# A change to a kernel

A Trainium2 kernel in raw Bass for eight cores. Each change is traced through the code before it is run; then its result is given, and at the end why.

## The inputs

From the reference program:

~~~python
D_MODEL = 2048
BATCH = 4
SEQ = 2048
DEPTH = 1
DEC_BATCH = 128
DEC_SEQ = 8
CHUNK = 128
A_WIDTH = 1024
A_GROUPS = 4
A_GROUP_DIM = A_WIDTH // A_GROUPS
B_WIDTH = 1024
CONV_W = 3
N_MEM = 256
X_HEADS = 4
X_HEAD_DIM = D_MODEL // X_HEADS
D_FF = 4 * D_MODEL
EPS = 1e-6
IN_WIDTHS = (A_WIDTH, A_WIDTH, B_WIDTH, B_WIDTH, B_WIDTH, D_MODEL, D_MODEL)
IN_WIDTH = sum(IN_WIDTHS)
IN_SPLITS = tuple(int(s) for s in np.cumsum(IN_WIDTHS)[:-1])
def setup_inputs(seed: int = 0) -> dict:
    key = jax.random.key(seed)
    ks = jax.random.split(key, 32)
    f32 = jnp.float32
    def nrm(k, shape, scale=1.0):
        return jax.random.normal(k, shape, f32) * scale
    def gain(k, shape):
        return 1.0 + 0.1 * jax.random.normal(k, shape, f32)
    return {
        "x_prompt": nrm(ks[0], (BATCH, SEQ, D_MODEL)),
        "x_sample": nrm(ks[1], (DEC_BATCH, DEC_SEQ, D_MODEL)),
        "state_conv": nrm(ks[2], (DEPTH, DEC_BATCH, CONV_W - 1, B_WIDTH)),
        "cache_mem_k": nrm(ks[3], (DEPTH, DEC_BATCH, N_MEM, X_HEADS, X_HEAD_DIM)),
        "cache_mem_v": nrm(ks[4], (DEPTH, DEC_BATCH, N_MEM, X_HEADS, X_HEAD_DIM)),
        "mem_prompt": nrm(ks[5], (BATCH, N_MEM, D_MODEL)),
        "norm_mix_g": gain(ks[6], (DEPTH, D_MODEL)),
        "w_in": nrm(ks[7], (DEPTH, D_MODEL, IN_WIDTH), D_MODEL ** -0.5),
        "ln_v_g": gain(ks[8], (DEPTH, A_WIDTH)),
        "ln_v_b": nrm(ks[9], (DEPTH, A_WIDTH), 0.02),
        "w_spatial": nrm(ks[10], (DEPTH, A_GROUPS, CHUNK, CHUNK), CHUNK ** -0.5),
        "b_spatial": gain(ks[11], (DEPTH, A_GROUPS, CHUNK)),
        "conv_w": nrm(ks[12], (DEPTH, CONV_W, B_WIDTH), CONV_W ** -0.5),
        "w_branch_a": nrm(ks[13], (DEPTH, A_WIDTH, D_MODEL), A_WIDTH ** -0.5),
        "w_branch_b": nrm(ks[14], (DEPTH, B_WIDTH, D_MODEL), B_WIDTH ** -0.5),
        "w_mix_out": nrm(ks[15], (DEPTH, D_MODEL, D_MODEL), D_MODEL ** -0.5),
        "norm_x_g": gain(ks[16], (DEPTH, D_MODEL)),
        "norm_mem_g": gain(ks[17], (DEPTH, D_MODEL)),
        "w_q": nrm(ks[18], (DEPTH, D_MODEL, D_MODEL), D_MODEL ** -0.5),
        "w_k": nrm(ks[19], (DEPTH, D_MODEL, D_MODEL), D_MODEL ** -0.5),
        "w_v": nrm(ks[20], (DEPTH, D_MODEL, D_MODEL), D_MODEL ** -0.5),
        "w_x_out": nrm(ks[21], (DEPTH, D_MODEL, D_MODEL), D_MODEL ** -0.5),
        "norm_mlp_g": gain(ks[22], (DEPTH, D_MODEL)),
        "w_up": nrm(ks[23], (DEPTH, D_MODEL, D_FF), D_MODEL ** -0.5),
        "w_down": nrm(ks[24], (DEPTH, D_FF, D_MODEL), D_FF ** -0.5),
        "norm_final_g": gain(ks[25], (D_MODEL,)),
    }
~~~

## The kernel

This version passes the check below. Parts that the changes do not touch are left out, as marked.

~~~python
import numpy as np
from contextlib import ExitStack
import concourse.bass as bass
import concourse.mybir as mybir
from concourse.bass_utils import run_bass_kernel_spmd
F32 = mybir.dt.float32
BF16 = mybir.dt.bfloat16
AF = mybir.ActivationFunctionType
ALU = mybir.AluOpType
AX = mybir.AxisListType
NCORES = 8
P = 128
D = 2048
KC = 16
NPR = 1024
NSM = 128
TO = NPR + NSM
TX = TO + 2
NT = 3
NW = TO // NT
AW = 1024
EPS = 1e-6
OFF_U, OFF_V, OFF_B, OFF_C, OFF_XIN, OFF_GA, OFF_GB = 0, 1024, 2048, 3072, 4096, 5120, 7168
SCALE = 512 ** -0.5
NB = 3
NKV = 7
SLAB = 4096
BLK = 1024
TH = TO // 2
TQ = TH // 2
PRODS = (2, 5, 1, 4, 3, 7, 6)
V_AFTER = {"cx1": 0, "bu0": 1, "bu1": 2, "bu2": 3, "bu3": 4, "bu4": 5, "bu5": 6, "bu6": 7}
CXBU = ["cx0", "cx1"] + [n for c in range(6) for n in ("bu%d" % c, "cx%d" % (c + 2))] + ["bu6", "bu7"]
def pe_order():
    o = [("x", k) for k in range(KC)]
    for s in range(3):
        for ti in range(9):
            if s or ti >= 7:
                o.append(("v", s, ti))
            if (s, ti) == (1, 3):
                o += [("rb", 0, 0), ("rb", 0, 1)]
            if (s, ti) == (1, 5):
                o.append(("rb", 0, 2))
            if s == 2 and ti < 4:
                o.append(("ms", ti))
            if (s, ti) == (2, 7):
                o.append(("mb",))
    for n in CXBU:
        c = int(n[2])
        o += [("C", c), ("I", c)] if n[:2] == "cx" else [("B", c), ("Z", c), ("U", c)]
        if n in V_AFTER:
            o += [("V", V_AFTER[n], 0), ("V", V_AFTER[n], 1)]
    for jj in range(8):
        j = 2 * jj
        o += [("GA", j), ("GA", j + 1), ("GB", j), ("GB", j + 1), ("K", j), ("K", j + 1)]
        o += [("BA", j), ("BB", j), ("BA", j + 1), ("BB", j + 1)]
    for k in range(KC):
        o.append(("mix", k))
        if k:
            o.append(("st", 1, k - 1))
    o += [("qs",), ("st", 1, 15), ("qse",)]
    for c in range(4):
        o.append(("q", 0, c))
        o += [("k", 0, b) for b in range((0, 7, 10, 13)[c], (7, 10, 13, 16)[c])]
    o += [("sp", 0, p) for p in range(4)]
    for h in range(1, 4):
        n_vv = (0, 2, 2, 2, 2, 2, 3, 3) if h > 1 else (0, 0, 0, 4, 3, 3, 3, 3)
        o.append(("ss", h - 1))
        for i in range(8):
            o.append(("q" if i % 2 else "qa", h, i // 2))
            if i == 0:
                o.append(("ts", h - 1))
            if h == 1 and i in (1, 2):
                o.append(("tp", 0, i - 1))
            o += [("vv", h - 1, b) for b in range(sum(n_vv[:i]), sum(n_vv[:i + 1]))]
        o += [("pv", h - 1, 0), ("pv", h - 1, 1), ("sp", h, 0), ("pv", h - 1, 2), ("pv", h - 1, 3)]
        for k in range(KC):
            o += [("xo", h - 1, k), ("k", h, k)]
            if k in (3, 6, 9):
                o.append(("sp", h, k // 3))
            if k in (13, 15):
                o.append(("tp", h, (k - 13) // 2))
    o += [("ss", 3)] + [("pv", 3, c) for c in range(4)]
    for k in range(KC):
        o.append(("xp", k))
        if k == 0:
            o.append(("ts", 3))
        if k >= 2:
            o.append(("st", 2, k - 2))
        if k >= 1:
            o.append(("vv", 3, k - 1))
    o.append(("vv", 3, 15))
    o += [("xs", 0), ("xs", 1), ("st", 2, 14), ("st", 2, 15), ("sts", 2), ("up", 0, 0), ("rb", 2, 0), ("rb", 2, 1),
          ("rb", 2, 2), ("up", 0, 1)]
    o += [("up", 0, j) for j in range(2, KC)]
    for fg in range(4):
        if fg:
            o += [("up", fg, j) for j in range(KC)]
        for m in range(8):
            for i in PRODS:
                if i == 6 and fg == 3 and m:
                    o.append(("st3", m - 1))
                o.append(("dm", fg, m, i))
    o += [("st3", 7), ("rbf",)]
    return o
def act_order():
    o = [("sq", 0, k) for k in range(KC)] + [("rs", 0)]
    for s in range(3):
        for ti in range(9):
            o += [("vc", s, ti), ("vs", s, ti)]
            if (s, ti) == (1, 3):
                o += [("rbc", 0, 0), ("rbc", 0, 1)]
            if (s, ti) == (1, 5):
                o.append(("rbc", 0, 2))
            if (s, ti) in ((1, 5), (1, 7), (2, 1), (2, 3)):
                o.append(("msq", {(1, 5): 0, (1, 7): 1, (2, 1): 2, (2, 3): 3}[s, ti]))
            if (s, ti) == (2, 4):
                o.append(("mrs",))
    o += [("mbc",), ("lnsq",)] + [("vn", ti) for ti in range(9)]
    for c in range(8):
        o += [(n, c) for n in ("cs", "t0", "t0s", "pl", "pss")]
        if c:
            o += [("Vb", c - 1, 0), ("Vo", c - 1), ("Vb", c - 1, 1)]
    o += [("Vb", 7, 0), ("Vo", 7), ("Vb", 7, 1)]
    for jj in range(8):
        j = 2 * jj
        o += [("sg", j, 0), ("sg", j + 1, 0), ("sg", j, 1), ("sg", j + 1, 1)]
    for k in range(KC):
        o += [("sq", 1, k), ("xn", 1, k)]
    o.append(("rs", 1))
    o += [("stc", 0)] + [("ex", 0, t) for t in range(8)]
    for h in range(1, 4):
        o += [("sex", h - 1), ("tsc", h - 1)]
        if h == 1:
            o += [("tpc", 0, 0), ("tpc", 0, 1)]
        o += [("osc", h - 1), ("pvc", h - 1, 0), ("pvc", h - 1, 2)]
        o += [("ex", h, t) for t in range(8)] + [("tpc", h, 0), ("stc", h), ("tpc", h, 1)]
    o += [("sex", 3), ("pvc", 3, 0), ("pvc", 3, 2), ("tsc", 3)]
    for k in range(KC):
        o.append(("sq", 2, k))
        if k % 2:
            o.append(("xn", 2, k))
    o += [("osc", 3), ("sqs", 2), ("rs", 2)] + [("rbc", 2, t) for t in range(3)]
    for fg in range(4):
        o += [("us", fg, j) for j in range(KC)]
    o += [("sq", 3, k) for k in range(KC)] + [("rs", 3)]
    return o
def dve_order():
    o = [("c", i) for i in range(4)] + [("X", k) for k in range(KC)]
    o += [("rc", 0), ("dg", 0), ("dgh",), ("c", 4), ("c", 5), ("rr",)]
    o += [("mn", q) for q in range(4)] + [("mrc",), ("mdg",)]
    o += [("ln", i) for i in range(9)]
    def tiles(*ts):
        return [(n, t) for t in ts for n in (("lg", "lb") if t < 8 else ("lg", "lf", "lb"))]
    def cx(c):
        return [("t1", c), ("t1h", c)], [(n, c) for n in ("p01", "p2", "ps", "ph", "a1", "a1s", "a2", "a2s", "cr")]
    for n in CXBU:
        c = int(n[2])
        if n[:2] == "cx":
            a, b = cx(c)
            if c == 0:
                o += tiles(0, 1) + a + tiles(2, 3) + b + tiles(4)
            elif c == 1:
                o += a + tiles(5, 6) + b + tiles(7, 8)
            else:
                o += a + b
        else:
            o += [(m, c) for m in ("yb", "z01", "z2", "zr", "zs", "zrs", "ya")]
    for jj in range(8):
        j = 2 * jj
        o += [("g", j, 0), ("g", j + 1, 0), ("g", j, 1), ("g", j + 1, 1)]
        o += [("Kb", j), ("Ko", j), ("Kb", j + 1), ("Ko", j + 1)]
        o += [("ma", j), ("mc", j), ("mm", j), ("ma", j + 1), ("mc", j + 1), ("mm", j + 1)]
    o += [("r1", k) for k in range(KC)] + [("rc", 1)]
    o += [("qs",)] + [("q", 0, c) for c in range(4)]
    for p in range(4):
        o += [("mx", 0, p), ("nm", 0, p)]
    for h in range(1, 4):
        o += [("smx", h - 1), ("snm", h - 1)]
        if h == 1:
            o.append(("ri", 0))
        o += [("sri", h - 1), ("spn", h - 1)]
        if h == 1:
            o.append(("pn", 0))
        o += [("q", h, c) for c in range(4)]
        o += [("pvc", h - 1, 1), ("mx", h, 0), ("nm", h, 0), ("pvc", h - 1, 3)]
        for k in range(KC):
            o.append(("xo", h - 1, k))
            if k in (3, 6, 9):
                o += [("mx", h, k // 3), ("nm", h, k // 3)]
            if k == 11:
                o += [("ri", h), ("pn", h)]
    o += [("smx", 3), ("snm", 3), ("sri", 3), ("spn", 3), ("pvc", 3, 1), ("pvc", 3, 3)]
    for k in range(KC):
        o.append(("xp", k))
        if k % 2 == 0:
            o.append(("xn", 2, k))
    o += [("xsa", 0), ("xsa", 1), ("xns",), ("rc", 2), ("dg", 2)]
    for fg in range(4):
        for c in range(8):
            if c == 7:
                o += [("wp", fg, 0), ("w1", fg, 0)]
            o.append(("ur", fg, 2 * c))
            if c:
                o += [(n, fg, c - 1) for n in ("h1", "h2", "h3", "h4")]
            o.append(("ur", fg, 2 * c + 1))
        o += [(n, fg, 7) for n in ("h1", "h2", "h3", "h4")]
        for m in range(8):
            o += [(n, fg, m) for n in ("w3", "w4", "d2", "d5", "d1", "d4", "d3")]
            if m < 7:
                o += [("wp", fg, m + 1), ("w1", fg, m + 1)]
            o += [("d7", fg, m), ("d6", fg, m)]
            if fg == 3 and m:
                o.append(("ss", m - 1))
    o += [("ss", 7), ("rc", 3), ("dg", 3)] + [("y", k) for k in range(KC)]
    return o
def slab_order():
    o = [(("v", s), "w_vx", s, ("v", max(s - 1, 0), 8)) for s in range(4)]
    for n in CXBU:
        c = int(n[2])
        if n[:2] == "cx":
            o.append((("cx", c), "w_cx", c, ("I", c)))
        else:
            o.append((("bu", c), "w_bu", c, ("U", c)))
        if n in V_AFTER:
            s = V_AFTER[n]
            o.append((("V", s), "w_v", s, ("V", s, 1)))
    for jj in range(8):
        o += [(("GA", jj), "w_ga", jj, ("GA", 2 * jj + 1)), (("GB", jj), "w_gb", jj, ("GB", 2 * jj + 1)),
              (("K", jj), "w_k", jj, ("K", 2 * jj + 1)), (("AB", jj), "w_ab", jj, ("BB", 2 * jj + 1))]
    o += [(("mix", s), "w_mix", s, ("mix", 2 * s + 1)) for s in range(8)]
    o += [(("q", 0, i), "w_q", i, ("q", 0, 2 * i + 1)) for i in range(2)]
    for h in range(1, 4):
        o += [(("q", h, i), "w_q", 2 * h + i, ("q", h, 2 * i + 1)) for i in range(2)]
        o += [(("xo", h - 1, i), "w_xo", 2 * (h - 1) + i, ("xo", h - 1, 8 * i + 7)) for i in range(2)]
    o += [(("xo", 3, i), "w_xo", 6 + i, ("xs", 1)) for i in range(2)]
    for fg in range(4):
        o += [(("up", fg, i), "w_up", 8 * fg + i, ("up", fg, 2 * i + 1)) for i in range(8)]
        o += [(("down", fg, i), "w_down", 8 * fg + i, ("dm", fg, i, 6)) for i in range(8)]
    return o
def set_units():
    o = []
    for u in pe_order():
        n = u[0]
        if n == "C":
            o.append((u, "dve", ("t1h", u[1])))
        elif n == "I":
            o.append((u, "dve", ("ph", u[1])))
        elif n == "B":
            o.append((u, "dve", ("yb", u[1])))
        elif n == "U":
            o.append((u, "dve", ("ya", u[1])))
        elif n in ("GA", "GB"):
            o.append((u, "dve", ("g", u[1], 0 if n == "GA" else 1)))
        elif n in ("BA", "BB"):
            o.append((u, "dve", ("ma" if n == "BA" else "mc", u[1])))
        elif n == "mix":
            o.append((u, "dve", ("r1", u[1])))
        elif n == "qa" or (n == "q" and u[1] == 0):
            o.append((("q", u[1], u[2]), "dve", ("q", u[1], u[2])))
        elif n == "sp" and u[1] == 0 and u[2] != 2:
            o.append((u, "act", ("ex", 0, 2 * u[2] + 1)))
        elif n == "pv":
# ... lines 264 to 271 left out
def build_program():
    nc = bass.Bass("TRN2", target_bir_lowering=False)
    def din(name, shape):
        return nc.dram_tensor(name, list(shape), F32, kind="ExternalInput").ap()
    def dout(name, shape):
        return nc.dram_tensor(name, list(shape), F32, kind="ExternalOutput").ap()
# ... lines 278 to 282 left out
    W = {n: din(n, [cnt, P, SLAB]) for n, cnt in (
        ("w_vx", 4), ("w_cx", 8), ("w_bu", 8), ("w_ga", 8), ("w_gb", 8), ("w_ab", 8), ("w_k", 8), ("w_v", 8),
        ("w_mix", 8), ("w_q", 8), ("w_xo", 8), ("w_up", 32), ("w_down", 32))}
    gains = din("gains", [P, 5, KC])
# ... lines 287 to 296 left out
    convs_o = dout("convs", [P, 8, 16, 2])
    chunkv_o = dout("chunkv", [NSM, AW])
    PE = {n: i + 1 for i, n in enumerate(pe_order())}
    ACT = {n: i + 1 for i, n in enumerate(act_order())}
    DVE = {n: i + 1 for i, n in enumerate(dve_order())}
# ... lines 302 to 306 left out
    def slab_in(i):
        return 16 * sum(slab_slot[j] == slab_slot[i] for j in range(2, i + 1))
    def slab_before(i):
        return max(j for j in range(i) if slab_slot[j] == slab_slot[i])
    def v_number(s, ti):
        return ti - 7 if s == 0 else 2 + 9 * (s - 1) + ti
    def v_bank_reader(n):
        if n < 6:
            return ("vs", 0, n)
        m = n - 6
        return ("vs", 0, 7 + m) if m < 2 else ("vs", 1 + (m - 2) // 9, (m - 2) % 9)
# ... lines 318 to 325 left out
    with es:
        def sb(name, shape, dt=F32):
            return es.enter_context(nc.sbuf_tensor(name, list(shape), dt))
        def pst(name, shape, dt=F32):
            return es.enter_context(nc.psum_tensor(name, list(shape), dt))
        BIG = sb("BIG", [P, 16 * TX // 2 + 16 * TO // 2])
        X = BIG[:, 0:8 * TX].bitcast(BF16).rearrange("p (k t) -> p k t", k=KC)
        Y = BIG[:, 8 * TX:8 * TX + 8 * TO].bitcast(BF16).rearrange("p (k t) -> p k t", k=KC)
        R = BIG[:, 0:16 * TO].rearrange("p (k t) -> p k t", k=KC)
        Mr = sb("M", [P, 8 * TO])
        vraw = Mr[:, :].rearrange("p (i n) -> p i n", i=9)
        Mb = Mr[:, :].bitcast(BF16)
        M = Mb.rearrange("p (k t) -> p k t", k=KC)
        H = M
        Q = Mb[:, 0:4 * TO].rearrange("p (c t) -> p c t", c=4)
        O = Mb[:, 4 * TO:8 * TO].rearrange("p (c t) -> p c t", c=4)
        pn = Mb[:, 8 * TO:8 * TO + 2048].rearrange("p (t m) -> p t m", t=8)
        expf = Mr[:, 5632:7680].rearrange("p (t m) -> p t m", t=8)
        PT = Mb[:, 15360:15360 + 2 * TO].rearrange("p (a t) -> p a t", a=2)
# ... lines 345 to 356 left out
        G = Zr[:, 3204:3204 + 4 * TO].rearrange("p (q t) -> p q t", q=4)
        UW = sb("UW", [P, 4096 + 2308 + 1536 + 256])
        Ur = UW[:, 0:4096]
        mst = Ur[:, :].rearrange("p (k m) -> p k m", k=KC)
        KT = Ur[:, 0:2048].bitcast(BF16).rearrange("p (k m) -> p k m", k=KC)
        Vb = Ur[:, 2048:4096].bitcast(BF16).rearrange("p (a d) -> p a d", a=2)
        HS = UW[:, 0:12 * TH].bitcast(BF16).rearrange("p (c q t) -> p c q t", c=8, q=3)
        tu = UW[:, 12 * TH:12 * TH + TO]
        sqsm = Ur[:, 2 * TO:2 * TO + 1024].bitcast(BF16).rearrange("p (k t) -> p k t", k=KC)
        wbuf = sb("wbuf", [P, NB, SLAB], BF16)
        S = UW[:, 4096:6404]
# ... lines 368 to 378 left out
        CA = UW[:, 6404:7940]
# ... lines 380 to 409 left out
        PS = pst("PS", [P, 8, 512])
# ... lines 411 to 416 left out
        def sem(name):
            return es.enter_context(nc.semaphore(name))
        pe_unit, act_op, dve_op = sem("pe_unit"), sem("act_op"), sem("dve_op")
# ... lines 420 to 425 left out
        xr_in = [sem("xr_in%d" % k) for k in range(KC)]
        kst_out = sem("kst_out")
        chunkv_out, conv_out, y_out = sem("chunkv_out"), sem("conv_out"), sem("y_out")
        block = es.enter_context(nc.Block())
        def t3(ap):
            return ap.rearrange("p (a t) -> p a t", a=NT)
        def q2(ap):
            return ap.rearrange("p (a t) -> p a t", a=2)
        def twice(ap):
            return ap.unsqueeze(1).to_broadcast([P, 2, 2, TQ])
        def h_of(j):
            return j // 2 + 8 * (j % 2)
        def vb_of(s, ti):
            return vbank[ti] if s == 0 and ti < 7 else vbank[v_number(s, ti) % 6]
        def v_cols(s):
            return slice(0, 512) if s == 0 else slice(256 + 256 * s, 512 + 256 * s)
        def acc_of(u):
            return acc[set_at[u] % 2]
        def sp_bank(h, p):
            return mb[1][:, :] if h or p == 2 else acc_of(("sp", h, p))[:, 0, :]
        @block.sync
        def _(e):
            e.dma_start(out=gn[:, :, :], in_=gains[:, :, :]).then_inc(gn_in, 16)
            for k in range(KC):
                if k == 3:
                    e.dma_start(out=ident_f[:, :], in_=ident[:, :]).then_inc(ident_in, 16)
                if k >= 3:
                    e.wait_ge(act_op, ACT["sq", 0, k - 3])
                    e.wait_ge(dve_op, DVE["X", k - 3])
                e.dma_start(out=xs[k % 3], in_=xT[k, :, :]).then_inc(xs_in[k % 3], 16)
            e.dma_start(out=mst, in_=mem[:, :, :]).then_inc(mem_in, 16)
            for dst, src in ((cw[:, :, :], cwt[:, :, :]), (sconvT, sconv[:, :, :]),
                             (bspb.rearrange("p g t -> p (g t)").unsqueeze(1), bsp[0:1, :].partition_broadcast(P))):
                e.dma_start(out=dst, in_=src).then_inc(const_in, 16)
            e.dma_start(out=lng.unsqueeze(1), in_=lnv[0:1, :].partition_broadcast(P)).then_inc(lnv_in, 16)
            e.dma_start(out=lnb.unsqueeze(1), in_=lnv[1:2, :].partition_broadcast(P)).then_inc(lnv_in, 16)
            e.wait_ge(dve_op, DVE["lf", 8])
            e.dma_start(out=chunkv_o[:, :], in_=vraw[:, 8, :]).then_inc(chunkv_out, 16)
            for s in range(8):
                e.wait_ge(act_op, ACT["Vo", s])
                e.dma_start(out=mv_o[:, s * 256:(s + 1) * 256], in_=kst).then_inc(kst_out, 16)
            e.wait_ge(act_op, ACT["pss", 7])
            e.dma_start(out=convp_o[:, :, :], in_=pl[:, :, :]).then_inc(conv_out, 16)
            e.dma_start(out=convs_o[:, :, :, :], in_=pss).then_inc(conv_out, 16)
            for m in range(8):
                e.wait_ge(dve_op, DVE["Ko", 2 * m + 1])
                e.dma_start(out=mk_o[:, 2 * m:2 * m + 2, :],
                            in_=kst.rearrange("p (a n) -> p a n", a=2)).then_inc(kst_out, 16)
            e.wait_ge(pe_unit, PE["GB", 15])
            for k in range(8):
                e.dma_start(out=R[:, k, :], in_=xT[k, :, 0:TO]).then_inc(xr_in[k], 16)
            e.wait_ge(pe_unit, PE["BB", 15])
            for k in range(8, KC):
                e.dma_start(out=R[:, k, :], in_=xT[k, :, 0:TO]).then_inc(xr_in[k], 16)
            for k in range(KC):
                e.wait_ge(dve_op, DVE["y", k])
                e.dma_start(out=y_o[k, :, :], in_=R[:, k, :]).then_inc(y_out, 16)
            e.wait_ge(y_out, 16 * KC)
            e.wait_ge(conv_out, 32)
            e.wait_ge(chunkv_out, 16)
            e.wait_ge(kst_out, 16 * 16)
        @block.gpsimd
        def _(e):
            for i in range(4):
                if i >= 2:
                    e.wait_ge(dve_op, DVE["X", 3 * i - 5])
                e.dma_start(out=wbuf[:, i // 2, (i % 2) * 2048:(i % 2) * 2048 + 2048],
                            in_=W["w_vx"][i // 2, :, (i % 2) * 2048:(i % 2) * 2048 + 2048]).then_inc(v_in[i], 16)
            e.wait_ge(dve_op, DVE["X", 8])
            loads = []
            for i, (name, w, row, last) in enumerate(slabs):
                if i < 2:
                    continue
                need = PE[slabs[slab_before(i)][3]] if i >= NB else 0
                loads.append((need, i, "w", i))
            for i, u in enumerate(kv_units):
                need = PE[kv_units[i - NKV]] if i >= NKV else PE["mix", 0]
                loads.append((need, PE[u], u[0], i))
# ... lines 504 to 519 left out
        def _(e):
            def slab(name, nk=KC):
                i = slab_at[name]
                e.wait_ge(w_in[slab_slot[i]], slab_in(i))
                return wbuf[:, slab_slot[i], :].rearrange("p (k n) -> p k n", k=nk)
            def take_set(u):
                n = set_at[u]
                if n >= 2:
                    _, eng, op = sets[n - 2]
                    if eng == "act":
                        e.wait_ge(act_op, ACT[op])
                    else:
                        e.wait_ge(dve_op, DVE[op])
                else:
                    e.wait_ge(act_op, ACT["vs", 2, 8])
                return acc[n % 2]
            def linear(a, wb, col, src, k0=0, ks=range(KC), nk=KC, halo=False):
                for k in ks:
                    for t in range(NT):
                        w = NW + 2 if halo and t == NT - 1 else NW
                        m = e.matmul(a[:, t, 0:w], lhsT=wb[:, k0 + k, col:col + P],
                                     rhs=src[:, k0 + k, t * NW:t * NW + w], start=(k == 0), stop=(k == nk - 1))
                return m
            def stat(bank, k, tiles):
                for t in range(tiles):
                    c0 = t * P if t < 9 else TX - P
                    m = e.matmul(bank[:, t:t + 1], lhsT=sqr[:, k % 2, c0:c0 + P], rhs=ones_b[:, 0:1],
                                 start=(k == 0 and t == 0), stop=(k == KC - 1), skip_group_check=True)
                return m
            for u in pe_order():
# ... lines 550 to 563 left out
                    n = 256 if s else 512
                    if s:
                        wb = slab(("v", s + 1))
                    e.wait_ge(act_op, ACT[v_bank_reader(v_number(s, ti))])
                    for k in range(KC):
                        m = e.matmul(vb_of(s, ti)[:, 0:n], lhsT=X[:, k, ti * P:(ti + 1) * P], rhs=wb[:, k, :],
                                     start=(k == 0), stop=(k == KC - 1))
                    m.then_inc(pe_unit, 1)
                elif kind == "rb":
                    n, t = u[1], u[2]
                    if t == 0:
                        e.wait_ge(dve_op, DVE["dgh",] if n == 0 else DVE["dg", n])
                    if t == 2:
                        e.wait_ge(act_op, ACT["rbc", n, 0])
                    if n == 0 and t == 0:
                        e.wait_ge(act_op, ACT["vs", 0, 6])
                    m = e.matmul(mb[t % 2][:, 0:NW], lhsT=ones_f[:, :],
                                 rhs=dg[:, 3 * t:3 * t + 3, :].rearrange("p i t -> p (i t)"), start=True, stop=True)
                    if n == 0 and t == 2:
                        m = e.matmul(mb[0][:, NW:NW + 2], lhsT=ones_f[:, :], rhs=dgh, start=True, stop=True)
                    m.then_inc(pe_unit, 1)
                elif kind in ("C", "I"):
                    a = take_set(u)
                    wb = slab(("cx", u[1]))
                    linear(a, wb, 0 if kind == "C" else P, X, halo=True).then_inc(pe_unit, 1)
                elif kind in ("B", "U"):
                    a = take_set(u)
                    wb = slab(("bu", u[1]))
                    if kind == "U":
                        e.matmul(a[:, 0, NW:NW + P], lhsT=Y[:, u[1], NPR:TO], rhs=WsT[:, 1, u[1] // 2, :], start=True,
                                 stop=True)
                    linear(a, wb, 0 if kind == "B" else P, X).then_inc(pe_unit, 1)
                elif kind == "Z":
                    c = u[1]
                    if c == 0:
                        e.wait_ge(dve_op, DVE["lb", 8])
                    e.wait_ge(act_op, ACT["Vb", c, 1])
                    for ti in range(8):
                        m = e.matmul(mb[ti // 4][:, (ti % 4) * P:(ti % 4 + 1) * P], lhsT=Y[:, c, ti * P:(ti + 1) * P],
                                     rhs=WsT[:, 0, c // 2, :], start=True, stop=True)
                    m.then_inc(pe_unit, 1)
                elif kind in ("GA", "GB"):
                    a = take_set(u)
                    wb = slab((kind, u[1] // 2))
                    linear(a, wb, (u[1] % 2) * P, X).then_inc(pe_unit, 1)
                elif kind in ("BA", "BB"):
                    a = take_set(u)
                    wb = slab(("AB", u[1] // 2))
                    if u == ("BA", 0):
                        e.wait_ge(dve_op, DVE["ya", 7])
                    linear(a, wb, (u[1] % 2) * P, Y, 0 if kind == "BA" else 8, range(8), 8).then_inc(pe_unit, 1)
                elif kind == "ms":
                    q = u[1]
                    e.wait_ge(act_op, ACT["msq", q])
                    if q == 0:
                        e.wait_ge(act_op, ACT["rbc", 0, 1])
                    for kk in range(4):
                        for mt in range(2):
                            m = e.matmul(mb[1][:, mt:mt + 1], lhsT=msq[:, q % 2, kk, mt * P:(mt + 1) * P],
                                         rhs=ones_b[:, 0:1], start=(q == 0 and kk == 0 and mt == 0),
                                         stop=(q == 3 and kk == 3), skip_group_check=True)
                    m.then_inc(pe_unit, 1)
                elif kind == "mb":
                    e.wait_ge(dve_op, DVE["mdg",])
                    e.wait_ge(act_op, ACT["rbc", 0, 2])
                    e.matmul(mb[0][:, 0:256], lhsT=ones_f[:, :], rhs=mdg.rearrange("p i m -> p (i m)"), start=True,
                             stop=True).then_inc(pe_unit, 1)
                elif kind == "K":
                    n = u[1]
                    wb = slab(("K", n // 2))
                    if n < 2:
                        e.wait_ge(dve_op, DVE["z2", 7])
                    if n >= 2:
                        e.wait_ge(dve_op, DVE["Ko", n - 2])
                    for k in range(KC):
                        m = e.matmul(mb[n % 2][:, 0:256], lhsT=wb[:, k, (n % 2) * P:(n % 2 + 1) * P], rhs=mnT[:, k, :],
                                     start=(k == 0), stop=(k == KC - 1))
                    m.then_inc(pe_unit, 1)
                elif kind == "V":
                    s, mt = u[1], u[2]
                    wb = slab(("V", s))
                    if s:
                        e.wait_ge(dve_op, DVE["z01" if mt == 0 else "z2", s - 1])
                    else:
                        e.wait_ge(act_op, ACT["mbc",])
                        e.wait_ge(dve_op, DVE["mn", 3])
                    for k in range(KC):
                        m = e.matmul(mb[mt][:, 0:256], lhsT=mnT[:, k, mt * P:(mt + 1) * P], rhs=wb[:, k, :],
                                     start=(k == 0), stop=(k == KC - 1))
                    m.then_inc(pe_unit, 1)
                elif kind == "mix":
                    k = u[1]
                    a = take_set(u)
                    wb = slab(("mix", k // 2))
                    if k == 0:
                        e.wait_ge(dve_op, DVE["mm", 13])
                        linear(a, wb, 0, M, ks=range(14))
                        e.wait_ge(dve_op, DVE["mm", 15])
                        linear(a, wb, 0, M, ks=range(14, KC)).then_inc(pe_unit, 1)
                    else:
                        linear(a, wb, (k % 2) * P, M).then_inc(pe_unit, 1)
                elif kind == "st":
                    n, k = u[1], u[2]
                    e.wait_ge(act_op, ACT["sq", n, k])
                    if n == 1 and k == 0:
                        e.wait_ge(dve_op, DVE["Ko", 15])
                    if n == 2 and k == 0:
                        e.wait_ge(act_op, ACT["tsc", 3])
                    stat(mb[0] if n == 2 else mb[1], k, 8 if n == 2 else 9).then_inc(pe_unit, 1)
                elif kind in ("qs", "qse"):
                    ws = [slab(("q", 0, i)) for i in range(2)]
                    e.wait_ge(act_op, ACT["xn", 1, 14 if kind == "qs" else 15])
                    for k in (range(15) if kind == "qs" else range(15, KC)):
                        for c in range(4):
                            m = e.matmul(mb[0][:, c * P:(c + 1) * P], lhsT=ws[c // 2][:, k, (c % 2) * P:(c % 2 + 1) * P],
                                         rhs=X2[:, k, NPR:TO], start=(k == 0 and c == 0), stop=(k == KC - 1),
                                         skip_group_check=True)
                    m.then_inc(pe_unit, 1)
                elif kind == "q" and u[1] == 0:
# ... lines 683 to 713 left out
                elif kind == "k":
# ... lines 715 to 718 left out
                    if b == 0:
                        e.wait_ge(dve_op, DVE["q", h, 3] if h else DVE["qs",])
                        if h:
                            e.wait_ge(act_op, ACT["tsc", h - 1])
                    for mt in range(2):
                        for c in range(4):
                            m = e.matmul(mb[0][:, mt * P + 8 * b:mt * P + 8 * b + 8],
                                         lhsT=kk[:, c, mt * P:(mt + 1) * P], rhs=Q[:, c, NPR + 8 * b:NPR + 8 * b + 8],
                                         start=(c == 0), stop=(c == 3))
                    m.then_inc(pe_unit, 1)
                elif kind == "ss":
                    e.wait_ge(act_op, ACT["stc", u[1]])
                    for mt in range(2):
                        m = e.transpose(out=mb[0][:, 256 + mt * P:256 + (mt + 1) * P], in_=sts[:, mt * P:(mt + 1) * P],
                                        identity=ident_f[:, :])
                    m.then_inc(pe_unit, 1)
                elif kind == "tp":
                    h, mt = u[1], u[2]
                    if mt == 0:
                        e.wait_ge(dve_op, DVE["pn", h])
                    else:
                        e.wait_ge(act_op, ACT["tpc", h, 0])
                    o = mb[1][:, :].bitcast(BF16)
                    for t in range(8):
                        m = e.transpose(out=o[:, t * P:(t + 1) * P], in_=pn[:, t, mt * P:(mt + 1) * P],
                                        identity=ident_b[:, :])
                    m.then_inc(pe_unit, 1)
                elif kind == "ts":
                    e.wait_ge(dve_op, DVE["spn", u[1]])
                    o = mb[0][:, 0:128].bitcast(BF16)
                    for mt in range(2):
                        m = e.transpose(out=o[:, mt * P:(mt + 1) * P], in_=pns[:, mt * P:(mt + 1) * P],
                                        identity=ident_b[:, :])
                    m.then_inc(pe_unit, 1)
                elif kind == "vv":
# ... lines 754 to 760 left out
                    for c in range(4):
                        for mt in range(2):
                            m = e.matmul(mb[1][:, c * P + 8 * b:c * P + 8 * b + 8], lhsT=vk[:, mt, c * P:(c + 1) * P],
                                         rhs=PT[:, mt, NPR + 8 * b:NPR + 8 * b + 8], start=(mt == 0), stop=(mt == 1))
                    m.then_inc(pe_unit, 1)
                elif kind == "pv":
# ... lines 767 to 770 left out
                    for hf in range(2):
                        for mt in range(2):
                            m = e.matmul(a[:, hf, :], lhsT=Vb[:, mt, (4 * h + c) * P:(4 * h + c + 1) * P],
                                         rhs=PT[:, mt, hf * 512:(hf + 1) * 512], start=(mt == 0), stop=(mt == 1))
                    m.then_inc(pe_unit, 1)
                elif kind == "xo":
# ... lines 777 to 901 left out
        def _(e):
            for u in act_order():
# ... lines 904 to 939 left out
                elif kind == "vc":
                    s, ti = u[1], u[2]
                    e.wait_ge(pe_unit, PE["x", 15] if s == 0 and ti < 7 else PE["v", s, ti])
                    n = 256 if s else 512
                    e.activation(out=vraw[:, ti, v_cols(s)], in_=vb_of(s, ti)[:, 0:n], func=AF.Copy,
                                 accum_out=vsum[:, ti, s:s + 1]).then_inc(act_op, 1)
                elif kind == "vs":
# ... lines 947 to 952 left out
                elif kind == "rbc":
# ... lines 954 to 956 left out
                    e.copy(out=rbc[:, t * NW:t * NW + w], in_=mb[t % 2][:, 0:w]).then_inc(act_op, 1)
                elif kind == "lnsq":
                    e.wait_ge(dve_op, DVE["ln", 5])
                    e.activation(out=lnt[:, 6, :], in_=lnt[:, 5, :], func=AF.Sqrt, scale=1.0, bias=epsc).then_inc(
                        act_op, 1)
                elif kind == "vn":
                    ti = u[1]
                    if ti == 0:
                        e.wait_ge(act_op, ACT["lnsq",])
                        e.wait_ge(dve_op, DVE["ln", 8])
                    e.activation(out=vraw[:, ti, :], in_=vraw[:, ti, :], func=AF.Identity, scale=lnt[:, 4, ti:ti + 1],
                                 bias=lnt[:, 5, ti:ti + 1]).then_inc(act_op, 1)
                elif kind == "cs":
# ... lines 970 to 1001 left out
                elif kind == "mrs":
                    e.wait_ge(pe_unit, PE["ms", 3])
                    e.activation(out=mrt, in_=mb[1][:, 0:2], func=AF.Sqrt, scale=1.0 / D, bias=epsc).then_inc(act_op, 1)
                elif kind == "mbc":
                    e.wait_ge(pe_unit, PE["mb",])
                    e.copy(out=rbm, in_=mb[0][:, 0:256]).then_inc(act_op, 1)
                elif kind == "sg":
# ... lines 1009 to 1011 left out
                    e.activation(out=G[:, q, :], in_=G[:, q, :], func=AF.Sigmoid).then_inc(act_op, 1)
                elif kind == "Vb":
                    s, mt = u[1], u[2]
                    e.wait_ge(pe_unit, PE["V", s, mt])
                    e.activation(out=Vb[:, mt, s * 256:(s + 1) * 256], in_=mb[mt][:, 0:256], func=AF.Copy,
                                 scale=mrt[:, mt:mt + 1]).then_inc(act_op, 1)
                elif kind == "Vo":
                    s = u[1]
                    if s:
# ... lines 1021 to 1057 left out
        def _(e):
            for u in dve_order():
# ... lines 1060 to 1100 left out
                elif kind == "ln":
# ... lines 1102 to 1108 left out
                    if i == 6:
                        e.wait_ge(act_op, ACT["lnsq",])
                    else:
                        e.wait_ge(dve_op, DVE[u] - 1)
# ... lines 1113 to 1135 left out
                elif kind == "lg":
                    t = u[1]
                    if t == 0:
                        e.wait_ge(lnv_in, 32)
                    e.wait_ge(act_op, ACT["vn", t])
                    e.tensor_tensor(out=vraw[:, t, :], in0=vraw[:, t, :], in1=lng, op=ALU.mult).then_inc(dve_op, 1)
                elif kind == "lf":
                    e.wait_ge(dve_op, DVE["lg", u[1]])
                    e.tensor_tensor(out=vraw[:, 8, :], in0=vraw[:, 8, :], in1=lnb, op=ALU.add).then_inc(dve_op, 1)
                elif kind == "lb":
                    t = u[1]
                    o = Y[:, 0:8, t * P:(t + 1) * P]
                    src = vraw[:, t, :].rearrange("p (c n) -> p c n", c=8)
                    if t < 8:
                        e.wait_ge(dve_op, DVE["lg", t])
                        e.tensor_tensor(out=o, in0=src, in1=lnb.rearrange("p (c n) -> p c n", c=8),
                                        op=ALU.add).then_inc(dve_op, 1)
                    else:
                        e.wait_ge(dve_op, DVE["lf", 8])
                        e.tensor_copy(out=o, in_=src).then_inc(dve_op, 1)
                elif kind == "t1":
# ... lines 1157 to 1209 left out
                elif kind == "yb":
# ... lines 1211 to 1213 left out
                    e.tensor_tensor(out=t3(Y[:, 8 + c, :]), in0=acc_of(("B", c))[:, :, 0:NW], in1=t3(conv[:, c % 2, :]),
                                    op=ALU.mult).then_inc(dve_op, 1)
                elif kind == "z01":
                    c = u[1]
                    e.wait_ge(pe_unit, PE["Z", c])
                    if c:
                        e.wait_ge(dve_op, DVE["ya", c - 1])
                    e.tensor_tensor(out=tz[:, 0:4 * P].rearrange("p (i t) -> p i t", i=4),
                                    in0=mb[0][:, :].rearrange("p (i t) -> p i t", i=4),
                                    in1=bspb[:, c // 2, :].unsqueeze(1).to_broadcast([P, 4, P]),
                                    op=ALU.add).then_inc(dve_op, 1)
                elif kind == "z2":
                    c = u[1]
                    e.tensor_tensor(out=tz[:, 4 * P:8 * P].rearrange("p (i t) -> p i t", i=4),
# ... lines 1228 to 1230 left out
                elif kind == "zr":
                    e.wait_ge(dve_op, DVE["z2", u[1]])
                    e.tensor_tensor(out=tz[:, 0:NPR], in0=tz[:, 0:NPR], in1=rbc[:, 0:NPR], op=ALU.mult).then_inc(
                        dve_op, 1)
# ... lines 1235 to 1276 left out
                elif kind == "mm":
                    j = u[1]
                    if j == 0:
                        e.wait_ge(chunkv_out, 16)
                    e.wait_ge(dve_op, DVE["mc", j])
                    e.tensor_tensor(out=M[:, j, :], in0=G[:, 2 * (j % 2), :], in1=G[:, 2 * (j % 2) + 1, :],
# ... lines 1283 to 1461 left out
_CACHE = {}
def _program():
    if "nc" not in _CACHE:
        _CACHE["nc"] = build_program()
    return _CACHE["nc"]
def _slabs(w, ncol=256):
    rows, cols = w.shape
    return np.ascontiguousarray(w.reshape(rows // P, P, cols // ncol, ncol).transpose(2, 1, 0, 3)).reshape(
        cols // ncol, P, -1)
def _make_in_maps(x_prompt, x_sample, state_conv, cache_mem_k, cache_mem_v, mem_prompt,
           norm_mix_g, w_in, ln_v_g, ln_v_b, w_spatial, b_spatial, conv_w,
           w_branch_a, w_branch_b, w_mix_out, norm_x_g, norm_mem_g, w_q, w_k, w_v,
           w_x_out, norm_mlp_g, w_up, w_down, norm_final_g):
    f = np.float32
    A = lambda a: np.ascontiguousarray(np.asarray(a, dtype=f))
    x_prompt, x_sample = A(x_prompt), A(x_sample)
    state_conv, cache_mem_k, cache_mem_v, mem_prompt = A(state_conv), A(cache_mem_k), A(cache_mem_v), A(mem_prompt)
    def fm(gv):
        return np.asarray(gv, dtype=f).reshape(KC, P).T
# ... lines 1481 to 1493 left out
    def cols(off, n=AW):
        return wi[:, off:off + n].reshape(D, n // P, P)
    def pair(a, b):
        return np.concatenate([a, b], axis=2).reshape(D, -1)
# ... lines 1498 to 1503 left out
    shared = dict(
# ... lines 1505 to 1507 left out
        w_gb=_slabs(wi[:, OFF_GB:OFF_GB + D]), w_ab=_slabs(np.concatenate([wa, wb], axis=0)),
        w_k=_slabs(A(w_k[0])), w_v=_slabs(A(w_v[0])), w_mix=_slabs(A(w_mix_out[0])), w_q=_slabs(A(w_q[0])),
        w_xo=np.ascontiguousarray(w_xo).reshape(8, P, SLAB), w_up=_slabs(w_u), w_down=w_dn,
        gains=gains, cwt=cwt, lnv=lnv, wsp=wsp, bsp=bsp, ident=ident, triu=triu)
# ... lines 1512 to 1555 left out
def kernel(**inputs):
    in_maps = _make_in_maps(**inputs)
    nc = _program()
    res = run_bass_kernel_spmd(nc, in_maps, core_ids=list(range(NCORES)))
    return _assemble(res.results)
~~~

## The check

Each version is built for the chip and then run in the instruction-level simulator with its race detector on. The run must end, and the outputs must be finite and agree with the reference within bounds. A version can fail by a data race, a semaphore race, a deadlock, NaN or inf, wrong values, a read of memory that it has not written, or a refusal by the build. The simulator fills memory that was never written with NaN and refuses most reads of bytes that still belong to an earlier tile.

## Change 1, to the kernel above

~~~diff
--- before.py
+++ after.py
@@ -29,7 +29,6 @@
 TH = TO // 2
 TQ = TH // 2
 PRODS = (2, 5, 1, 4, 3, 7, 6)
-V_AFTER = {"cx1": 0, "bu0": 1, "bu1": 2, "bu2": 3, "bu3": 4, "bu4": 5, "bu5": 6, "bu6": 7}
 CXBU = ["cx0", "cx1"] + [n for c in range(6) for n in ("bu%d" % c, "cx%d" % (c + 2))] + ["bu6", "bu7"]
 def pe_order():
     o = [("x", k) for k in range(KC)]
@@ -45,11 +44,10 @@
                 o.append(("ms", ti))
             if (s, ti) == (2, 7):
                 o.append(("mb",))
+    o += [("V", s, mt) for s in range(8) for mt in range(2)]
     for n in CXBU:
         c = int(n[2])
         o += [("C", c), ("I", c)] if n[:2] == "cx" else [("B", c), ("Z", c), ("U", c)]
-        if n in V_AFTER:
-            o += [("V", V_AFTER[n], 0), ("V", V_AFTER[n], 1)]
     for jj in range(8):
         j = 2 * jj
         o += [("GA", j), ("GA", j + 1), ("GB", j), ("GB", j + 1), ("K", j), ("K", j + 1)]
@@ -116,12 +114,12 @@
                 o.append(("msq", {(1, 5): 0, (1, 7): 1, (2, 1): 2, (2, 3): 3}[s, ti]))
             if (s, ti) == (2, 4):
                 o.append(("mrs",))
-    o += [("mbc",), ("lnsq",)] + [("vn", ti) for ti in range(9)]
+    o += [("mbc",), ("lnsq",)]
+    for s in range(8):
+        o += [("vn", ti) for ti in ((0, 1, 2), (3, 4), (5, 6), (7, 8))[s]] if s < 4 else []
+        o += [("Vb", s, 0), ("Vo", s), ("Vb", s, 1)]
     for c in range(8):
         o += [(n, c) for n in ("cs", "t0", "t0s", "pl", "pss")]
-        if c:
-            o += [("Vb", c - 1, 0), ("Vo", c - 1), ("Vb", c - 1, 1)]
-    o += [("Vb", 7, 0), ("Vo", 7), ("Vb", 7, 1)]
     for jj in range(8):
         j = 2 * jj
         o += [("sg", j, 0), ("sg", j + 1, 0), ("sg", j, 1), ("sg", j + 1, 1)]
@@ -159,11 +157,8 @@
         if n[:2] == "cx":
             a, b = cx(c)
             if c == 0:
-                o += tiles(0, 1) + a + tiles(2, 3) + b + tiles(4)
-            elif c == 1:
-                o += a + tiles(5, 6) + b + tiles(7, 8)
-            else:
-                o += a + b
+                o += tiles(*range(9))
+            o += a + b
         else:
             o += [(m, c) for m in ("yb", "z01", "z2", "zr", "zs", "zrs", "ya")]
     for jj in range(8):
@@ -216,15 +211,13 @@
     return o
 def slab_order():
     o = [(("v", s), "w_vx", s, ("v", max(s - 1, 0), 8)) for s in range(4)]
+    o += [(("V", s), "w_v", s, ("V", s, 1)) for s in range(8)]
     for n in CXBU:
         c = int(n[2])
         if n[:2] == "cx":
             o.append((("cx", c), "w_cx", c, ("I", c)))
         else:
             o.append((("bu", c), "w_bu", c, ("U", c)))
-        if n in V_AFTER:
-            s = V_AFTER[n]
-            o.append((("V", s), "w_v", s, ("V", s, 1)))
     for jj in range(8):
         o += [(("GA", jj), "w_ga", jj, ("GA", 2 * jj + 1)), (("GB", jj), "w_gb", jj, ("GB", 2 * jj + 1)),
               (("K", jj), "w_k", jj, ("K", 2 * jj + 1)), (("AB", jj), "w_ab", jj, ("BB", 2 * jj + 1))]
@@ -459,11 +452,11 @@
                 e.dma_start(out=dst, in_=src).then_inc(const_in, 16)
             e.dma_start(out=lng.unsqueeze(1), in_=lnv[0:1, :].partition_broadcast(P)).then_inc(lnv_in, 16)
             e.dma_start(out=lnb.unsqueeze(1), in_=lnv[1:2, :].partition_broadcast(P)).then_inc(lnv_in, 16)
-            e.wait_ge(dve_op, DVE["lf", 8])
-            e.dma_start(out=chunkv_o[:, :], in_=vraw[:, 8, :]).then_inc(chunkv_out, 16)
             for s in range(8):
                 e.wait_ge(act_op, ACT["Vo", s])
                 e.dma_start(out=mv_o[:, s * 256:(s + 1) * 256], in_=kst).then_inc(kst_out, 16)
+            e.wait_ge(dve_op, DVE["lf", 8])
+            e.dma_start(out=chunkv_o[:, :], in_=vraw[:, 8, :]).then_inc(chunkv_out, 16)
             e.wait_ge(act_op, ACT["pss", 7])
             e.dma_start(out=convp_o[:, :, :], in_=pl[:, :, :]).then_inc(conv_out, 16)
             e.dma_start(out=convs_o[:, :, :, :], in_=pss).then_inc(conv_out, 16)
@@ -597,7 +590,10 @@
                     c = u[1]
                     if c == 0:
                         e.wait_ge(dve_op, DVE["lb", 8])
-                    e.wait_ge(act_op, ACT["Vb", c, 1])
+                    if c:
+                        e.wait_ge(dve_op, DVE["z2", c - 1])
+                    else:
+                        e.wait_ge(act_op, ACT["Vb", 7, 1])
                     for ti in range(8):
                         m = e.matmul(mb[ti // 4][:, (ti % 4) * P:(ti % 4 + 1) * P], lhsT=Y[:, c, ti * P:(ti + 1) * P],
                                      rhs=WsT[:, 0, c // 2, :], start=True, stop=True)
@@ -643,7 +639,7 @@
                     s, mt = u[1], u[2]
                     wb = slab(("V", s))
                     if s:
-                        e.wait_ge(dve_op, DVE["z01" if mt == 0 else "z2", s - 1])
+                        e.wait_ge(act_op, ACT["Vo", s - 1] if mt == 0 else ACT["Vb", s - 1, 1])
                     else:
                         e.wait_ge(act_op, ACT["mbc",])
                         e.wait_ge(dve_op, DVE["mn", 3])
~~~

### Trace

1. Hunks in the diff's order.
   - `V_AFTER` is deleted.
   - `pe_order`: all sixteen `("V", s, mt)` now stand between `("v", 2, 8)` and `("C", 0)`. They use `mb[0]` and `mb[1]`.
   - `act_order`: the `vn` tiles go out as 3, 2, 2, 2, with `Vb`, `Vo`, `Vb` of `s` after each group, before `("cs", 0)`.
   - `dve_order`: all nine LN tiles precede `t1` of channel 0.
   - `slab_order`: the eight `w_v` slabs follow the four `w_vx` slabs.
   - Sync queue: the `mv_o` stores precede the `chunkv_o` store.
   - `Z` waits on `z2` of c-1, or on `("Vb", 7, 1)` for c = 0. `V` waits on `Vo` or `Vb` of s-1.

2. First V. `V(0, 0)` overwrites `mb[0]`, last written by `("mb",)`; it waits `ACT["mbc",]`, whose op is `e.copy(out=rbm, in_=mb[0][:, 0:256])`. `V(0, 1)` overwrites `mb[1]`, which held the `ms` sums. Their reader `mrs` stands in `act_order` at (2, 4), before `mbc`. The Trainium skill on PSUM says that ScalarE's queue is strict FIFO, and a completed `mbc` count includes the increment of `mrs`. `rb(0, 1)` used `mb[1]` too; `ms` 0 waits `rbc(0, 1)`. Both banks are free at the first V.

3. Could a V overwrite a bank that ACT still reads? For s = 1, mt = 0 the wait is `ACT["Vo", 0]`, which has `Vb(0, 0)` before it, so both possible readers of `mb[0]` are done. For mt = 1 it is `ACT["Vb", 0, 1]`, after all three ops of s = 0. At s = 4 the waits name `Vo` 3 and `Vb(3, 1)`, and at s = 7 `Vo` 6 and `Vb(6, 1)`. Whichever bank the left-out body of `Vo` reads, it is covered by the mt = 0 wait for `mb[0]` and by the mt = 1 wait for `mb[1]`. In the other direction, `Vb` waits `PE["V", s, mt]`.

4. Z against V and Z against Z. `Z(0)` writes all of `mb[0]` and `mb[1]` and waits `ACT["Vb", 7, 1]`, the last V reader. `Z(1)` waits `DVE["z2", 0]`; `z01` reads `mb[0]`, and `z2`, next on the DVE queue, takes the second half. `Z(7)` waits `z2` 6. After that `K(0)` and `K(1)` wait `DVE["z2", 7]`, unchanged. The old V wait on `z01`/`z2` protected Z's results from V; no V comes after a Z now, so that removed wait has nothing left to guard.

5. Operands of the early V. `mnT` is covered by `DVE["mn", 3]` on s = 0, and later V follow on the same queue. The scale `mrt` is written by `mrs`; if `mrc` rewrites it, then `mdg` follows `mrc` on DVE, `mb` waits `mdg`, and `mbc` waits `mb`, so the value is final before `Vb`. The target `Vb = Ur[:, 2048:4096]` lies over half of `mst`. Are reads of `mst` still outstanding? `mn` 3 is waited on by `V(0)`, and `msq` 3 is earlier on ACT, with `ms` 3 and `mrs` waiting in between. The overlay is dead by then.

6. Slabs, three buffers. With rotation over NB = 3, indices run `v` 0..3, `V` 0..7 at 4..11, `cx0` at 12. The `V0` load would need slab 1's last unit `("v", 0, 8)`; `V1` needs `("v", 1, 8)`; `V2` needs `("v", 2, 8)`; `V3` needs `("V", 0, 1)`; `cx0` needs `("V", 5, 1)`. Each needed unit precedes the consumer in `pe_order`, and both lists now put V before C. The derived tables use names, so PE, ACT and DVE numbers follow. The exact slot assignment is left out, but the order gives no reversed need.

7. Circular waits. PE at V needs the slabs, `mn` 3, `mbc`, then `Vo`/`Vb`. ACT goes `lnsq` (DVE `ln` 5), `vn` 0..2 (`ln` 8), `Vb(0, 0)`. The `ln` ops precede every tile on DVE and are not behind any PE unit after `v`. `Vo` presumably needs the previous `kst` store; its wait is left out. The sync queue reaches `ACT["Vo", s]` with no earlier wait on `lf`. Had the `chunkv` store stayed first, sync would wait `lf` 8, which needs `vn` 8, placed after `Vo` 2 in ACT; that possible cycle is what the moved sync lines avoid. Now stores 0, 1, 2 let `Vo` proceed, `vn` 7 and 8 run before `Vb(3, 0)`, and DVE gets to `lf` 8.

8. DVE front. `tiles(*range(9))` needs only `vn`, `lnv_in` and preceding tiles. For t = 8 the order is `lg`, `lf`, `lb`, matching the waits `DVE["lg", 8]` and `DVE["lf", 8]`. `t1` 0 follows; meanwhile PE can fill `C(0)` and `I(0)` in the two accumulator sets, and `C(1)` waits `t1h` 0. Nothing among the tiles needs `C`, so there is no loop. `lb` writes `Y[:, 0:8]`, and `Z(0)` still waits `lb` 8; the sample matmul in `U(0)` follows `Z(0)` on PE.

9. Lost back-pressure in the conv loop. `conv[:, c % 2, :]` is reused at c + 2; was it the old V that kept ACT from running ahead? `cx2` follows `bu0`, and `C(2)` takes the set after `B(0)`, released by `yb` 0, the reader of the conv slot. `I(2)` waits `ya` 0. So `t0` 2, which works on the product of `C(2)` and `I(2)`, cannot overtake `yb` 0, and the same distance holds to `cx7` against `bu5`. The accumulator chain keeps this order without V.

10. Staging. `kst` is written earlier than before, while LN tiles are pending. Its definition is left out. A 256-word staging area agrees with the trailing 256 words of `UW`, but that is not shown. `kst_out` increments stay 8 + 8, matching `16 * 16`. `chunkv_o` later still reads `vraw[:, 8, :]`, and `mm` 0 waits `chunkv_out`. A use of `V_AFTER` in left-out lines cannot be checked.

11. Weighing. Bank hand-offs, slab order, queue order and the store order all close on printed lines. The riskiest new access is `V(s, 0)` overwriting `mb[0]` right after the preceding reads; `e.wait_ge(act_op, ACT["Vo", s - 1] ...)` closes it. What remains is a possible alias of `kst` with live LN data. The forecast is a pass.

Verdict before the run: it passes the check (chance of passing: 84 in 100).

### Result

The version passed the check. It also gave the right result on a Trainium2 chip.

## Why change 1 passed

A near version deadlocked:

~~~text
DeadlockException: Deadlock detected!
simulate(): machine quiescent with 5 timeline(s) still parked — deadlock:
  Core 0: ACT waits for SP, SP waits for DVE, DVE waits for ACT.
  Core 0: ACT is stuck at I-18161 (EventSemaphore, just before kernel.py:1018): kst_out (Sem142) is 0 and must be >= 16. SP I-99 (DMACopy, kernel.py:459) would add 16, but comes 3 instructions after I-96, where SP is stuck; 15 more instructions would add to it.
[cut]
~~~

From that version to this one:

~~~diff
--- before.py
+++ after.py
@@ -453,9 +453,9 @@
             e.dma_start(out=lng.unsqueeze(1), in_=lnv[0:1, :].partition_broadcast(P)).then_inc(lnv_in, 16)
             e.dma_start(out=lnb.unsqueeze(1), in_=lnv[1:2, :].partition_broadcast(P)).then_inc(lnv_in, 16)
-            e.wait_ge(dve_op, DVE["lf", 8])
-            e.dma_start(out=chunkv_o[:, :], in_=vraw[:, 8, :]).then_inc(chunkv_out, 16)
             for s in range(8):
                 e.wait_ge(act_op, ACT["Vo", s])
                 e.dma_start(out=mv_o[:, s * 256:(s + 1) * 256], in_=kst).then_inc(kst_out, 16)
+            e.wait_ge(dve_op, DVE["lf", 8])
+            e.dma_start(out=chunkv_o[:, :], in_=vraw[:, 8, :]).then_inc(chunkv_out, 16)
             e.wait_ge(act_op, ACT["pss", 7])
             e.dma_start(out=convp_o[:, :, :], in_=pl[:, :, :]).then_inc(conv_out, 16)
~~~

The change sets the K/V-memory V work before the conv loop, so in `act_order` the ops `Vb`, `Vo` of s = 0, 1 and 2 now precede `("vn", 8)`. The order could most easily break on the sync queue. There the `mv_o` store of each slab adds 16 to `kst_out`, and ACT waits on that count before it goes on; the wait itself is in left-out lines, but the message names it.

In the near version, `e.wait_ge(dve_op, DVE["lf", 8])` stands before the eight stores. `lf` 8 follows `lg` 8, which waits `ACT["vn", 8]`. ACT is parked on `kst_out` "0 and must be >= 16", so it never reaches `vn` 8. That is the printed cycle: ACT waits for SP, SP for DVE, DVE for ACT. The zero count, with SP stuck three instructions before the store I-99, shows that not even the first store was issued; the parked op is likely `Vo` of s = 1.

In this version the stores come first and each waits only `ACT["Vo", s]`. ACT can therefore run on to `vn` 7 and 8, and then `lf` 8 and the `chunkv_o` store follow. Before the change all `vn` preceded every `Vo`, which protected the old store order. The deciding rule, that a queue parked on a wait issues nothing behind it, comes from the message.

The trace in hindsight. The forecast was right. Step 7 decided it: it names the moved sync lines and the cycle that they avoid, and it rested on a left-out `kst` wait, which the near version's message confirms.

Step 7 is right that `vn` 8 is placed after `Vo` 2 in ACT: `vn` 7 and 8 follow the ops of s = 2. 

Step 6 assumed the slot rotation, and step 10 guessed at the place of `kst` and left a use of `V_AFTER` in unseen lines open. The pass in the simulator and the right result on the chip settle these doubts for this version. The bank hand-offs of steps 2 to 4 recount correctly.

To carry over. When work on one engine is moved ahead of other work, check every queue that serves both in a fixed order: a store that frees a staging buffer must not sit behind a wait for something the stalled engine has yet to produce.
